# A change to a kernel

A Trainium2 kernel in Tile. Each change is traced through the code before it is run; then its result is given, and at the end why.

## The inputs

From the reference program:

~~~python
D_MODEL = 1024
BATCH = 1
SEQ = 512
DEPTH = 2
CHUNK = 64
N_META = 16
Q_BLOCK = 128
EPS = 1e-6
N_BRANCH = 4
CONV_W = D_MODEL // 4
CONV_K = 3
MLSTM_HEADS = 4
MLSTM_HEAD_DIM = D_MODEL // 16
MLSTM_W = MLSTM_HEADS * MLSTM_HEAD_DIM
S5_GROUP_CH = 16
S5_W = D_MODEL // 4
S5_GROUPS = S5_W // S5_GROUP_CH
S5_STATE = 64
S5_DT_MIN = 1e-3
S5_DT_MAX = 1e-1
S5_C_SCALE = 0.5
MLA_HEADS = 8
MLA_NOPE = 64
MLA_ROPE = 32
MLA_V = 64
MLA_Q_LORA = 3 * D_MODEL // 8
MLA_KV_LORA = D_MODEL // 4
ROPE_THETA = 10000.0
MLA_W = MLA_HEADS * MLA_V
BRANCH_WIDTHS = (CONV_W, MLSTM_W, S5_W, MLA_W)
MIX_W = CONV_W + MLSTM_W + S5_W + MLA_W
D_FF = 4 * D_MODEL
IN_SPLITS = (
    N_BRANCH * D_MODEL,
    CONV_W, CONV_W, CONV_W,
    MLSTM_W, MLSTM_W, MLSTM_W, MLSTM_W,
    MLSTM_HEADS, MLSTM_HEADS,
    S5_W,
    MLA_Q_LORA, MLA_KV_LORA, MLA_ROPE,
)
IN_W = sum(IN_SPLITS)
kernel_name = "chunk_causal_gated_hybrid_encoder"
~~~

The reference program's inputs, by name, type and shape:

~~~text
x: float32 [1, 512, 1024]
meta: float32 [16, 1024]
norm_gains: float32 [2, 4, 1024]
w_in: float32 [2, 1024, 6824]
conv_w: float32 [2, 3, 256]
mlstm_gate_b: float32 [2, 8]
mlstm_norm: float32 [2, 256]
s5_a_re: float32 [2, 16, 64]
s5_a_im: float32 [2, 16, 64]
s5_log_step: float32 [2, 16]
s5_b_re: float32 [2, 16, 64, 16]
s5_b_im: float32 [2, 16, 64, 16]
s5_c_re: float32 [2, 16, 16, 64]
s5_c_im: float32 [2, 16, 16, 64]
s5_d: float32 [2, 256]
s5_glu: float32 [2, 256, 512]
mla_q_norm: float32 [2, 384]
mla_kv_norm: float32 [2, 256]
mla_w_uq: float32 [2, 384, 768]
mla_w_ukv: float32 [2, 256, 1024]
w_branch: float32 [2, 1280, 1024]
w_out: float32 [2, 1024, 1024]
mlp_w1: float32 [2, 1024, 4096]
mlp_w2: float32 [2, 4096, 1024]
~~~

## The kernel

This version passes the check below. Parts that the changes do not touch are left out, as marked.

~~~python
import math
from contextlib import ExitStack
import numpy as np
import concourse.bass as bass
import concourse.tile as tile
from concourse import mybir
from concourse._compat import with_exitstack
F32 = mybir.dt.float32
F32R = mybir.dt.float32r
I32 = mybir.dt.int32
AF = mybir.ActivationFunctionType
ALU = mybir.AluOpType
AX = mybir.AxisListType
DEPTH = 2
D = 1024
META = 16
T = 528
TS = (0, 16, 144, 272, 400, 528)
CUT = 272
HALF = ((0, CUT), (CUT, T))
LAST = ((META, CUT), (CUT, T))
EPS = 1e-6
NEG = -1e30
NC = 132
TWO_PI_1 = 6.28125
TWO_PI_2 = 0.0019353071795864769
MAGIC = 12582912.0
SC = 96 ** -0.5
U_IN = 0
U_UKV = U_IN + 54
U_GLU = U_UKV + 2
U_BR = U_GLU + 1
U_OUT = U_BR + 10
U_W1 = U_OUT + 8
U_W2 = U_W1 + 32
NU = U_W2 + 32
U_UQ = NU
RAW = 3
NHALF = 16
HSZ = 8 * CUT
P_NG, P_CW, P_GB, P_MN = 0, 32, 38, 39
P_ARE, P_AIM, P_LS = 41, 49, 57
P_QN, P_KN, P_DT = 65, 68, 70
NPAR = 78
C_ID, C_TRI, C_MASK, C_BONE = 0, 128, 256, 260
NCST = 262
class Model:
    GRAIN = 16
    def __init__(self):
        self.base, self.seen, self.rings = {}, {}, {}
    def opened(self, t, tag, bufs):
        ring = self.rings.setdefault(tag, [])
        at = 0.0
        if len(ring) >= bufs:
            at = float(self.seen[ring.pop(0)][1].max())
        ring.append(t.name)
        w = math.prod(t.shape[1:])
        self.seen[t.name] = (w, np.full((2, 4, -(-w // self.GRAIN)), at))
    def cells(self, ap):
        m = self.seen.get(ap.name)
        if m is None:
            return None
        dims = [tuple(d) for d in ap.ap]
        p0, f0 = divmod(ap.offset, m[0])
        span = sum((n - 1) * s for s, n in dims[1:])
        g = self.GRAIN
        return m[1][:, p0 // 32:(p0 + dims[0][1] - 1) // 32 + 1, f0 // g:(f0 + span) // g + 1]
    def issue(self, eng, cost, out, ins, lat, fresh=True):
        o, t = self.cells(out), eng.t
        cs = [c for c in map(self.cells, ins) if c is not None]
# ... lines 71 to 80 left out
        self.last = max(self.last, eng.t + lat)
    last = 0.0
class Pool:
    def __init__(self, pool, bufs, model):
        self.pool, self.bufs, self.model = pool, bufs, model
    def tile(self, shape, dtype, tag=None, name=None, bufs=None):
        bufs = bufs or self.bufs
        k = {} if tag is None else {"tag": tag, "bufs": bufs}
        t = self.pool.tile(shape, dtype, name=name, **k)
        self.model.opened(t, tag or name, bufs)
        return t
class Engine:
    def __init__(self, eng, model, cost, note):
        self.eng, self.model, self.cost, self.note, self.t = eng, model, cost, note, 0.0
    def __getattr__(self, name):
        f = getattr(self.eng, name)
        def call(*a, **k):
            out = k.get("out", a[0] if a else None)
            ins = [x for x in a[1:] + tuple(k.values()) if hasattr(x, "offset") and x is not out]
            n = math.prod((k["in_"] if name == "tensor_reduce" else out).shape[1:])
            self.model.issue(self, self.cost(name, n), out, ins, 0.13)
            i = f(*a, **k)
            if self.note:
                self.note(i)
            return i
        return call
class Tensor:
    def __init__(self, eng, model, note):
        self.eng, self.model, self.note, self.t = eng, model, note, 0.0
    def matmul(self, out, lhsT, rhs, start, stop):
        n = math.prod(rhs.shape[1:])
        cost = 0.006 + max(0.21, n / 600.0) if rhs.dtype == F32 else 0.002 + max(0.053, n / 2400.0)
        self.model.issue(self, cost, out, (lhsT, rhs), 0.21, start)
        i = self.eng.matmul(out, lhsT=lhsT, rhs=rhs, start=start, stop=stop)
        if self.note:
            self.note(i)
    def transpose(self, out, in_, identity):
        self.model.issue(self, 0.11, out, (in_, identity), 0.21)
        i = self.eng.transpose(out, in_, identity)
        if self.note:
            self.note(i)
def dve_cost(name, n):
    if name == "reciprocal":
        return 0.07 + 0.0062 * n
    return 0.07 + n * (0.00065 if name in ("tensor_copy", "tensor_scalar") else 0.00104)
def act_cost(name, n):
    return 0.09 + 0.00083 * n
@with_exitstack
def trunk(ctx, tc, xT, wall, wuq, par, s5bc, cst, rot, augq, augk, out, dbg=None):
    nc = tc.nc
    note = getattr(dbg, "note", None)
    model = Model()
    PE = Tensor(nc.tensor, model, note)
    V = Engine(nc.vector, model, dve_cost, note)
    S = Engine(nc.scalar, model, act_cost, note)
    def pool(name, bufs, **k):
        return Pool(ctx.enter_context(tc.tile_pool(name=name, bufs=bufs, **k)), bufs, model)
    cp = pool(name="cp", bufs=1)
    big = pool(name="big", bufs=1)
    wraw = pool(name="wraw", bufs=RAW)
    whi = pool(name="whi", bufs=3)
    wlo = pool(name="wlo", bufs=3)
    tp = pool(name="tp", bufs=2)
    wk = pool(name="wk", bufs=5)
    sm = pool(name="sm", bufs=2)
# ... lines 146 to 148 left out
    dr = ctx.enter_context(tc.tile_pool(name="dr", bufs=1, space=bass.MemoryType.DRAM))
    ctx.enter_context(tc.manual_schedule())
    def mm_t():
        return mmp.tile([128, 512], F32, tag="mm", name="mm")
    def mx_t():
        return mxp.tile([128, 512], F32, tag="mx", name="mx")
    def ac_t():
        return acp.tile([128, 512], F32, tag="ac", name="ac")
    def wk_t():
        return wk.tile([128, T], F32, tag="wk", name="wk")
    def tq():
        return tp.tile([128, CUT], F32, tag="tq", name="tq", bufs=6)
    def gt_t():
        return tp.tile([128, CUT], F32, tag="gt", name="gt", bufs=2)
    def acc_t(n):
        return tp.tile([128, CUT], F32, tag="acc", name="acc", bufs=3)[:, :n]
    free = list(range(NHALF))
    class Half:
        def __init__(self):
            assert free, "no half arena is free"
            self.id = free.pop(0)
            self.t = big.tile([128, HSZ], F32, tag=f"H{self.id}", name=f"H{self.id}")
        def v(self, o, a, n):
            return self.t[:, o:o + a * n].rearrange("p (a n) -> p a n", n=n)
        def free(self):
            free.append(self.id)
    def release(*hs):
        for h in hs:
            for x in (h.hs if hasattr(h, "hs") else [h]):
                x.free()
    class Wide:
        def __init__(self):
            self.hs = [Half(), Half()]
            self.t = [h.v(0, 4, T) for h in self.hs]
        def at(self, m, c0, c1):
            return self.t[m // 4][:, m % 4, c0:c1]
    class Tok:
        def __init__(self):
            self.hs = [Half(), Half()]
            self.t = [h.v(0, 8, b - a) for h, (a, b) in zip(self.hs, HALF)]
        def at(self, m, c0, c1):
            i = c0 // CUT
            return self.t[i][:, m, c0 - HALF[i][0]:c1 - HALF[i][0]]
    def flat(ap):
        return lambda m, c0, c1: ap[:, m, c0:c1]
    def r(ap):
        return ap.bitcast(F32R)
    cs = cp.tile([128, NCST], F32, name="cs")
    pr = cp.tile([128, DEPTH, NPAR], F32, name="pr")
    ones = cp.tile([128, 128], F32, name="ones")
    zeros = cp.tile([4, 1], F32, name="zeros")
    ident = cs[:, C_ID:C_ID + 128]
    tri = cs[:, C_TRI:C_TRI + 128]
    pk = cp.tile([128, T], F32, name="pk")
    hspill = dr.tile([128, 8, T], F32, name="hspill")
    def tt(out, a, b, op):
        V.tensor_tensor(out=out, in0=a, in1=b, op=op)
    def ts(out, a, s1, op0, s2=None, op1=None):
        if op1 is None:
            V.tensor_scalar(out=out, in0=a, scalar1=s1, scalar2=None, op0=op0)
        else:
            V.tensor_scalar(out=out, in0=a, scalar1=s1, scalar2=s2, op0=op0, op1=op1)
    def stt(out, a, s, b, op0, op1):
        V.scalar_tensor_tensor(out=out, in0=a, scalar=s, in1=b, op0=op0, op1=op1)
    def act(out, a, func, **k):
        S.activation(out=out, in_=a, func=func, **k)
    def copy(out, a, scale=1.0):
        act(out, a, AF.Copy, scale=scale)
    def vcopy(out, a):
        V.tensor_copy(out, a)
    def split(hi, lo, x):
        copy(r(hi), x)
        tt(r(lo), x, hi, ALU.subtract)
    def rsqrt(v, n, rows=128):
        y = sm.tile([128, 8], F32, tag="rs_y", name="rs_y", bufs=4)[:rows, :n]
        t = sm.tile([128, 8], F32, tag="rs_t", name="rs_t")[:rows, :n]
        ts(y.bitcast(I32), v.bitcast(I32), 1, ALU.logical_shift_right)
        ts(y.bitcast(I32), y.bitcast(I32), -1.0, ALU.mult, float(0x5F3759DF), ALU.add)
        for _ in range(3):
            tt(t, y, y, ALU.mult)
            stt(t, t, -0.5, v, ALU.mult, ALU.mult)
            stt(y, t, 1.5, y, ALU.add, ALU.mult)
        return y
    def exp_exact(out, x, shape):
        def w(tag):
            t = sm.tile([128, 20], F32, tag=tag, name=tag, bufs=1)
            return t[:, :math.prod(shape)].rearrange("p (a b) -> p a b", b=shape[1])
        xc, k, q, p2 = w("ex_x"), w("ex_k"), w("ex_q"), w("ex_p")
        ts(xc, x, -87.0, ALU.max, 88.0, ALU.min)
        ts(k, xc, 1.4426950408889634, ALU.mult, MAGIC, ALU.add)
        ts(k, k, MAGIC, ALU.subtract)
        stt(xc, k, -0.693145751953125, xc, ALU.mult, ALU.add)
        stt(xc, k, -1.42860677e-06, xc, ALU.mult, ALU.add)
        ts(q, xc, 1.0 / 5040, ALU.mult)
        for f in (720.0, 120.0, 24.0, 6.0, 2.0, 1.0):
            stt(q, q, 1.0 / f, xc, ALU.add, ALU.mult)
        ts(p2.bitcast(I32), k, 127.0, ALU.add, 8388608.0, ALU.mult)
        stt(out, q, 1.0, p2, ALU.add, ALU.mult)
    def chunks_of(n):
        return [(0, 0), (128, 0)] + ([(n - 128, 384 - n)] if n > 256 else [])
    def col_sums(acc, n):
        ps = mx_t()
        ch = chunks_of(n)
        for i, (o, _) in enumerate(ch):
            PE.matmul(ps[:, i:i + 1], lhsT=acc[:, o:o + 128], rhs=ones[:, 0:1], start=True, stop=True)
        return ps[:, :len(ch)]
    def rows_of(y, n):
        dg = tq()
        pb = mx_t()
        for i, (o, skip) in enumerate(chunks_of(n)):
            a, b = o + skip, o + 128
            ts(dg[:, a:b], ident[:, skip:], y[:, i:i + 1], ALU.mult)
        for i, (o, skip) in enumerate(chunks_of(n)):
            a, b = o + skip, o + 128
            PE.matmul(pb[:, a:b], lhsT=ones, rhs=dg[:, a:b], start=True, stop=True)
        return pb[:, :n]
    def sumsq(acc, src, first, scale=1.0):
        if first:
            act(acc, src, AF.Square, scale=scale)
        else:
            sq = tq()[:, :acc.shape[1]]
            act(sq, src, AF.Square, scale=scale)
            tt(acc, acc, sq, ALU.add)
    def rnorm(acc, n, inv):
        ps = col_sums(acc, n)
        m = ps.shape[1]
        v = sm.tile([128, 4], F32, tag="cn_v", name="cn_v")[:, :m]
        ts(v, ps, inv, ALU.mult, EPS, ALU.add)
        return rsqrt(v, m)
    def prod(ps, terms, first=True, fin=True):
        n = len(terms)
        for i, (wh, wl, xh, xl) in enumerate(terms):
            PE.matmul(ps, lhsT=wh, rhs=xh, start=(first and i == 0), stop=False)
            PE.matmul(ps, lhsT=wh, rhs=xl, start=False, stop=False)
            PE.matmul(ps, lhsT=wl, rhs=xh, start=False, stop=(fin and i == n - 1))
    def terms(w, off, nk, xh, xl, c0, c1):
        hi, lo = w
        return [(hi[:, off + k * 128:off + k * 128 + 128], lo[:, off + k * 128:off + k * 128 + 128],
                 r(xh(k, c0, c1)), r(xl(k, c0, c1))) for k in range(nk)]
    gens = []
    SLACK = 2.5
    def spawn(g):
        e = [g, 0.0]
        gens.append(e)
        return e
    def step(e):
        model.last = PE.t
        try:
            x = next(e[0])
            e[1] = {0: PE.t, "w": PE.t + 0.01}.get(x, max(V.t, S.t) + 0.3)
        except StopIteration:
            gens.remove(e)
    def tick():
        while True:
            ran = False
            for e in list(gens):
                if e in gens and e[1] <= PE.t and max(V.t, S.t) < PE.t + SLACK:
                    step(e)
                    ran = True
            if not ran:
                return
    def drain(*es):
        while any(e in gens for e in es):
            PE.t = max(PE.t, min(e[1] for e in es if e in gens))
            for e in es:
                if e in gens:
                    step(e)
            for e in list(gens):
                if e not in es and e[1] <= PE.t:
                    step(e)
    order, extra = [], {}
    for l in range(DEPTH):
        def br(b, u):
            return sum([[U_IN + 22 + b * 8 + m] + ([u + m // 4] if m % 4 == 0 else []) for m in range(8)], [])
# ... lines 323 to 331 left out
    ptr = [0, 0, 0]
    def load():
        if ptr[0] < len(order):
            l_, u = order[ptr[0]]
            ap, n = (wuq[l_, u - U_UQ], 768) if u >= U_UQ else (wall[l_, u], 1024)
            raw = wraw.tile([128, 1024], F32, tag="raw", name="raw")
            nc.sync.dma_start(out=raw[:, :n], in_=ap)
            raws[ptr[0]] = (raw, n)
            ptr[0] += 1
    def cut():
        raw, n = raws.pop(ptr[1])
        key = order[ptr[1]]
        if key in extra:
            hi, lo = extra.pop(key)
        else:
            hi = whi.tile([128, 1024], F32R, tag="hi", name="hi")
            lo = wlo.tile([128, 1024], F32R, tag="lo", name="lo")
        copy(hi[:, :n], raw[:, :n])
        tt(lo[:, :n], raw[:, :n], hi[:, :n].bitcast(F32), ALU.subtract)
        units[ptr[1]] = (hi, lo)
        ptr[1] += 1
        load()
    def W(l_, u):
        assert order[ptr[2]] == (l_, u), (order[ptr[2]], l_, u)
        while ptr[1] <= min(ptr[2] + 1, len(order) - 1):
            cut()
        ptr[2] += 1
        return units.pop(ptr[2] - 1)
    def place(keys):
        hs = []
        for i in range(0, len(keys), 2):
            a, b = Half(), Half()
            hs += [a, b]
            for j, key in enumerate(keys[i:i + 2]):
                extra[key] = (r(a.t[:, j * 1024:j * 1024 + 1024]), r(b.t[:, j * 1024:j * 1024 + 1024]))
        return hs
    def gain(l, gi, m):
        return pr[:, l, P_NG + gi * 8 + m:P_NG + gi * 8 + m + 1]
    def scaled(l, gi, m, h, XH, XL, c0, c1):
        a, hi = h.at(m, c0, c1), XH.at(m, c0, c1)
        copy(r(hi), a, scale=gain(l, gi, m))
        stt(r(XL.at(m, c0, c1)), a, gain(l, gi, m), hi, ALU.mult, ALU.subtract)
    def stat_cols(h, c0, c1):
        acc = acc_t(c1 - c0)
        for m in range(8):
            sumsq(acc, h.at(m, c0, c1), m == 0)
            if m % 2:
                yield 0
        yield
        y = rnorm(acc, c1 - c0, 1.0 / D)
        yield
        return y
    def stat_rows(h, c0, c1, R):
        y = yield from stat_cols(h, c0, c1)
        copy(R[:, c0:c1], rows_of(y, c1 - c0))
    def stat_keep(h, c0, c1, keep):
        y = yield from stat_cols(h, c0, c1)
        vcopy(keep[:, :y.shape[1]], y)
    def chain(l, gi, h, y, acc, c0, c1, keep=None, nxt=None, then=None, store=False):
        n = c1 - c0
        if keep is None:
            rr = rnorm(acc, n, 1.0 / D)
        else:
            ps = col_sums(acc, n)
            m = ps.shape[1]
            q = sm.tile([128, 4], F32, tag="ch_q", name="ch_q")[:, :m]
            v = sm.tile([128, 4], F32, tag="ch_v", name="ch_v")[:, :m]
            tt(q, keep[:, :m], keep[:, :m], ALU.mult)
            stt(v, ps, 1.0 / D, q, ALU.mult, ALU.mult)
            tt(v, v, q, ALU.mult)
            ts(v, v, EPS, ALU.add)
            rr = rsqrt(v, m)
            tt(rr, rr, q, ALU.mult)
        yield
        P = rows_of(rr, n)
        yield 0
        for m in range(8):
            t = tq()[:, :n]
            a = h.at(m, c0, c1)
            stt(t, y.at(m, c0, c1), gain(l, gi, m), P, ALU.mult, ALU.mult)
            tt(a, a, t, ALU.add)
            if nxt:
                scaled(nxt[0], nxt[1], m, h, nxt[2], nxt[3], c0, c1)
            if store:
                nc.sync.dma_start(out=out[:, m, c0 - META:c1 - META], in_=a)
            yield 0
        if then:
            yield from then
    def conv(l, c, u, cb, yh, yl):
        yield
        y = wk_t()
        def cw(k):
            return pr[:, l, P_CW + c * 3 + k:P_CW + c * 3 + k + 1]
        ts(y, u[:, 0:T], cw(0), ALU.mult)
        stt(y, u[:, 1:T + 1], cw(1), y, ALU.mult, ALU.add)
        stt(y, u[:, 2:T + 2], cw(2), y, ALU.mult, ALU.add)
        tt(y, y, cb, ALU.mult)
        split(yh[:, c], yl[:, c], y)
        if dbg and l == 0:
            dbg(f"conv{c}", y)
    def s20(tag):
        return sm.tile([128, 5, 4], F32, tag=tag, name=tag, bufs=1)
    def spread(col, nq, nqt):
        rl = tq()[0:nq, :128 * nqt]
        vcopy(rl.rearrange("p (t d) -> p t d", d=64), col.unsqueeze(2).to_broadcast([nq, 2 * nqt, 64]))
        pb = mx_t()
        for t in range(nqt):
            PE.matmul(pb[:, t * 128:t * 128 + nq], lhsT=rl[:, t * 128:t * 128 + 128],
                      rhs=ident[0:nq, 0:nq], start=True, stop=True)
        return pb
    def mlstm(l, last, qk, vo, ym_h, ym_l, ready):
# ... lines 443 to 458 left out
        V.reciprocal(out=z, in_=z)
# ... lines 460 to 469 left out
        for hi_, (c0, c1) in enumerate(HALF):
# ... lines 471 to 480 left out
        V.tensor_tensor_scan(out=Mr, data0=zeros.to_broadcast([4, T]), data1=Gr, initial=0.0,
                             op0=ALU.add, op1=ALU.max)
# ... lines 483 to 519 left out
        def tail(num, den, q0, q1, p):
# ... lines 521 to 523 left out
            ab = sm.tile([128, 8], F32, tag="m_ab", name="m_ab")[0:nq, :2 * nqt]
            dc = sm.tile([128, 8], F32, tag="m_dc", name="m_dc")[0:nq, :2 * nqt]
# ... lines 526 to 537 left out
            for s0, n, h1 in parts:
# ... lines 539 to 545 left out
                for t in range(nt):
                    PE.matmul(pc[0:nq, t * 2:t * 2 + 2], lhsT=sq[:, t * 128:t * 128 + nq],
                              rhs=cs[:, C_BONE:C_BONE + 2], start=True, stop=True)
                v = sm.tile([128, 4], F32, tag="m_v", name="m_v")[0:nq, :2 * nt]
                ts(v, pc[0:nq, :2 * nt], 1.0 / 64, ALU.mult, EPS, ALU.add)
                rr = rsqrt(v, 2 * nt, nq)
                pb2 = spread(rr, nq, nt)
                y = tq()[:, :n]
                stt(y, h1, pr[:, l, P_MN + p:P_MN + p + 1], pb2[:, :n], ALU.mult, ALU.mult)
                split(ym_h[:, p, s0:s0 + n], ym_l[:, p, s0:s0 + n], y)
                if dbg and l == 0 and s0 == 272:
# ... lines 557 to 581 left out
        for st in steps:
# ... lines 583 to 595 left out
            for i in range(2):
# ... lines 597 to 600 left out
                if s0 == k0:
                    o = min(128, n)
                    if kt == 0:
                        md = tp.tile([16, 16], F32, tag="md", name="md")
# ... lines 605 to 617 left out
        while any(t in gens for t in tails):
# ... lines 619 to 621 left out
    def s5_params():
        def p16(nm):
            sp[nm] = cp.tile([128, DEPTH, 8], F32, name=f"s5_{nm}")
            return sp[nm]
        dt, mag, th, k, co, si, t1, t2 = (p16(x) for x in ("dt", "mag", "th", "k", "co", "si", "t1", "t2"))
        are, aim = pr[:, :, P_ARE:P_ARE + 8], pr[:, :, P_AIM:P_AIM + 8]
# ... lines 628 to 642 left out
        lre = sp["lre"] = cp.tile([128, 4, DEPTH, 8], F32, name="s5_lre")
        lim = sp["lim"] = cp.tile([128, 4, DEPTH, 8], F32, name="s5_lim")
        rre = sp["rre"] = cp.tile([128, 3, DEPTH, 8], F32, name="s5_rre")
        rim = sp["rim"] = cp.tile([128, 3, DEPTH, 8], F32, name="s5_rim")
        def cmul(ore, oim, are, aim, bre, bim):
            tt(t1, are, bre, ALU.mult)
            tt(t2, aim, bim, ALU.mult)
            tt(ore, t1, t2, ALU.subtract)
            tt(t1, are, bim, ALU.mult)
            tt(t2, aim, bre, ALU.mult)
            tt(oim, t1, t2, ALU.add)
# ... lines 654 to 666 left out
        V.reciprocal(out=den, in_=den)
# ... lines 668 to 682 left out
    def a3(t, o, a, n):
        return t[:, o:o + a * n].rearrange("p (a n) -> p a n", n=n)
    def s5_group(l, gp, u4, yt, ready, fill):
        p0 = gp * 4
        while len(free) < 4:
            yield "w"
        hs = [Half() for _ in range(4)]
        A1, A2, B1, B2 = (h.t for h in hs)
# ... lines 691 to 704 left out
        def p16(o):
            return a3(bc, o, 4, 16)
        def kq(t, o, k):
            return t[:, o:o + k * 64].rearrange("p (k a n) -> p k a n", a=4, n=16)
        def lam(t, k):
            return t[:, 0:k, l, p0:p0 + 4].unsqueeze(3).to_broadcast([128, k, 4, 16])
        def cm(ore, oim, are, aim, lre, lim, t1, t2):
            tt(t1, are, lre, ALU.mult)
            tt(t2, aim, lim, ALU.mult)
            tt(ore, t1, t2, ALU.subtract)
            tt(t1, are, lim, ALU.mult)
            tt(t2, aim, lre, ALU.mult)
            tt(oim, t1, t2, ALU.add)
# ... lines 718 to 833 left out
    def s5(l, su, yt, hsu, out_hl, ready):
        if l == 0:
            yield from s5_params()
        while not free:
            yield "w"
        hu = Half()
        u4 = a3(hu.t, 0, 8, NC)
        u4g = u4.rearrange("p (g a) c -> p g a c", g=2)
        def fill():
            for tau in range(4):
                for a in range(4):
                    src = su[32 * a:32 * a + 32].rearrange("p g (c t) -> p g c t", t=4)[:, :, :, tau]
                    f = copy if a % 2 else vcopy
                    f(u4g[32 * tau:32 * tau + 32, :, a, :], src)
                yield 0
        for gp in range(2):
            yield from s5_group(l, gp, u4, yt, ready, fill)
        release(hu)
        if dbg and l == 0:
            dbg("s5y", yt[:, 0])
        while not free:
            yield "w"
        h = Half()
        yh, yl = h.v(0, 2, T), h.v(2 * T, 2, T)
        for m in range(2):
            split(yh[:, m], yl[:, m], yt[:, m])
            yield 0
        release(hsu)
        out_hl.append((h, yh, yl))
    def lora_norm(l, raw, his, los, gcol, inv, halves):
        for c0, c1 in halves:
            acc = acc_t(c1 - c0)
            for i, t in enumerate(raw):
                sumsq(acc, t[:, c0:c1], i == 0)
            yield
            R = rows_of(rnorm(acc, c1 - c0, inv), c1 - c0)
            for i, t in enumerate(raw):
                xn = tq()[:, :c1 - c0]
                stt(xn, t[:, c0:c1], pr[:, l, gcol + i:gcol + i + 1], R, ALU.mult, ALU.mult)
                split(his[:, i, c0:c1], los[:, i, c0:c1], xn)
            yield
    def rope(src, p0, np_, c0, c1, cosT, sinT):
        n = c1 - c0
        sw, t1 = tq()[p0:p0 + np_, :n], tq()[p0:p0 + np_, :n]
        V.stream_shuffle(sw, src, mask=list(range(16, 32)) + list(range(16)))
        tt(t1, src, cosT[p0:p0 + np_, c0:c1], ALU.mult)
        tt(sw, sw, sinT[p0:p0 + np_, c0:c1], ALU.mult)
        return t1, sw
    def mla_attn(last, q3, k3_, vv, yq_h, yq_l):
        steps = [(p, j) for p in range(4) for j in range(1 if last else 0, 5)]
        ot = [None]
        def scores(p, j):
# ... lines 886 to 897 left out
            mxv = sm.tile([128, 4], F32, tag="a_mx", name="a_mx")[0:nq]
# ... lines 899 to 905 left out
            sums = sm.tile([128, 4], F32, tag="a_sm", name="a_sm")[0:nq]
# ... lines 907 to 919 left out
        def flip(p, j, Ps):
            nq = TS[j + 1] - TS[j]
            ptm = mx_t()
            tm = tp.tile([16, 256], F32, tag="tm", name="tm").rearrange("p (i n) -> p i n", n=128)
# ... lines 924 to 959 left out
        for st in steps + [None, None]:
# ... lines 961 to 963 left out
            yield
            a = scores(*st) if st is not None else None
            yield
    nc.sync.dma_start(out=pr, in_=par)
    h3 = Wide()
    load()
    for c0, c1 in HALF:
        for m in range(8):
            nc.sync.dma_start(out=h3.at(m, c0, c1), in_=xT[:, m, c0:c1])
        if c0 == 0:
            nc.sync.dma_start(out=cs, in_=cst)
            for _ in range(RAW - 1):
                load()
    V.memset(ones, 1.0)
    V.memset(zeros, 0.0)
    XH, XL = Tok(), Tok()
    R = tp.tile([128, T], F32, tag="R", name="R", bufs=1)
    stats = []
    for c0, c1 in HALF:
        for m in range(8):
            scaled(0, 0, m, h3, XH, XL, c0, c1)
        stats.append(spawn(stat_rows(h3, c0, c1, R)))
    keep = [cp.tile([128, 4], F32, name=f"keep{i}") for i in range(2)]
    chains = []
    for l in range(DEPTH):
        last = l == DEPTH - 1
        QH = LAST if last else HALF
        xh, xl = XH.at, XL.at
        pend = []
        def flush(n):
            while len(pend) > n or (pend and stats[pend[0][0]] not in gens):
                c, f = pend.pop(0)
                drain(stats[c])
                f()
        first = [15, 16] + list(range(15))
        LAG = 6
        lagh = place([(l, U_IN + first[j]) for j in range(3, LAG + 1)])
# ... lines 1001 to 1005 left out
        def take(lst):
            if not lst:
                lst.append(Half())
            return lst[0]
        def evac(i, ps, c0, c1):
            n = c1 - c0
            Rr = R[:, c0:c1]
            if i >= 15:
                tt(su[:, i - 15, c0:c1], ps, Rr, ALU.mult)
            elif i == 0:
                tt(pk[:, c0:c1], ps, Rr, ALU.mult)
                ts(pk[:, c0:c1], pk[:, c0:c1], pr[:, l, P_GB:P_GB + 1], ALU.add)
            elif i <= 4:
                d = take(hq).v(0, 4, T)[:, i - 1, c0:c1]
                if i <= 2:
                    tt(d, ps, Rr, ALU.mult)
                else:
                    stt(d, ps, 0.125, Rr, ALU.mult, ALU.mult)
            elif i <= 8:
                d = take(hvo).v(0, 4, T)[:, i - 5, c0:c1]
                tt(d, ps, Rr, ALU.mult)
                if i > 6:
                    act(d, d, AF.Tanh, scale=0.5)
                    ts(d, d, 0.5, ALU.mult, 0.5, ALU.add)
            else:
                c, k = (i - 9) // 3, (i - 9) % 3
                cc, cb = (take(hct).v(0, 4, T)[:, 2 * c + x, c0:c1] for x in range(2))
                u = take(hcu).v(0, 2, T + 2)
                if i == 9 and c0 == 0:
                    V.memset(u[:, :, 0:2], 0.0)
                if k == 0:
                    tt(cc, ps, Rr, ALU.mult)
                    tt(cc, cc, Rr, ALU.mult)
                elif k == 1:
                    tt(u[:, c, 2 + c0:2 + c1], ps, cc, ALU.mult)
                else:
                    tt(cb, ps, Rr, ALU.mult)
            done[i] += 1
        def unit(w, i, c):
            c0, c1 = HALF[c]
            ps = mm_t()[:, :c1 - c0]
            prod(ps, terms(w, 0, 8, xh, xl, c0, c1))
            pend.append((c, lambda: evac(i, ps, c0, c1)))
            flush(2)
            tick()
        s5_out = []
        e_s5 = spawn(s5(l, su, yt, hsu, s5_out, lambda: done[15] == 2 and done[16] == 2))
        hym = None
        ws = []
        for j in range(LAG):
            ws.append(W(l, U_IN + first[j]))
            unit(ws[j], first[j], 0)
        if l:
            drain(chain_b)
        for j in range(LAG):
            unit(ws[j], first[j], 1)
        e_cv, e_ml = [], None
        for j in range(LAG, 17):
# ... lines 1064 to 1066 left out
            if j == LAG:
                flush(0)
                release(*lagh)
                if l:
                    release(*chains)
                    for i in range(2):
                        nc.sync.dma_start(out=hspill[:, 4 * i:4 * i + 4], in_=h3.t[i])
                release(h3)
            if first[j] == 8:
                flush(0)
# ... lines 1077 to 1091 left out
        def gate(w, dst_of):
            for i, (c0, c1) in enumerate(QH):
                ps = mm_t()[:, :c1 - c0]
                prod(ps, terms(w, 0, 8, xh, xl, c0, c1))
                g = dst_of(i)
                tt(g, ps, R[:, c0:c1], ALU.mult)
                act(g, g, AF.Tanh, scale=0.5)
                tick()
# ... lines 1100 to 1151 left out
        raw = [wk_t() for _ in range(5)]
# ... lines 1153 to 1192 left out
        for c0, c1 in HALF:
# ... lines 1194 to 1207 left out
        hi, lo = W(l, U_UKV + 1)
# ... lines 1209 to 1232 left out
        h3 = Wide()
        for i in range(2):
            nc.sync.dma_start(out=h3.t[i], in_=(hspill if l else xT)[:, 4 * i:4 * i + 4])
        MH, ML = Tok(), Tok()
        for c0, c1 in QH:
            for m in range(8):
                split(MH.at(m, c0, c1), ML.at(m, c0, c1), mg.at(m, c0, c1))
        release(mg)
        Y = Wide()
        accs = [acc_t(c1 - c0) for c0, c1 in QH]
        lagh = place([(l, U_OUT + m) for m in range(4, 8)])
        def outp(m, c, w):
            c0, c1 = QH[c]
            ps = mm_t()[:, :c1 - c0]
            prod(ps, terms(w, 0, 8, MH.at, ML.at, c0, c1))
            copy(Y.at(m, c0, c1), ps, scale=0.5)
            sumsq(accs[c], ps, m == 0, scale=0.5)
            tick()
        XH, XL = Tok(), Tok()
        xh, xl = XH.at, XL.at
        def to_mlp(c):
            c0, c1 = QH[c]
            return chain(l, 1, h3, Y, accs[c], c0, c1, nxt=(l, 2, XH, XL),
                         then=stat_keep(h3, c0, c1, keep[c]))
        ws = []
        for m in range(8):
            ws.append(W(l, U_OUT + m))
            outp(m, 0, ws[m])
            if m < 4:
                outp(m, 1, ws[m])
        ea = spawn(to_mlp(0))
        for m in range(4, 8):
            outp(m, 1, ws[m])
        drain(ea)
        release(MH, ML, *lagh)
        eb = spawn(to_mlp(1))
        hid = [(Tok(), Tok())]
        lagh = place([(l, U_W1 + m) for m in range(3, LAG + 1)])
        def up(m, c, w):
            c0, c1 = QH[c]
            n = c1 - c0
            ps = mm_t()[:, :n]
            prod(ps, terms(w, 0, 8, xh, xl, c0, c1))
            hh, hl = hid[m % 16 // 8]
            t = gt_t()[:, :n]
            act(t, ps, AF.Relu)
            hi = hh.at(m % 8, c0, c1)
            act(r(hi), t, AF.Square)
            tt(t, t, t, ALU.mult)
            tt(r(hl.at(m % 8, c0, c1)), t, hi, ALU.subtract)
            tick()
        ws = []
        for m in range(LAG):
            ws.append(W(l, U_W1 + m))
            up(m, 0, ws[m])
        drain(eb)
        for m in range(LAG):
            up(m, 1, ws[m])
        for m in range(LAG, 16):
            w = W(l, U_W1 + m)
            if m == 8:
                release(Y, *lagh)
# ... lines 1295 to 1297 left out
        FF = Wide()
        def down(d, m, c, w, first=True, fin=True, ps=None):
            c0, c1 = QH[c]
            n = c1 - c0
            ps = ps if ps is not None else mm_t()[:, :n]
            for kg in range(2):
                prod(ps, terms(w[kg], 0, 8, hid[kg][0].at, hid[kg][1].at, c0, c1), kg == 0, kg == 1)
            a = FF.at(m, c0, c1)
            if d == 0:
                copy(a, ps)
            else:
                tt(a, ps, a, ALU.add)
                sumsq(accs[c], a, m == 0)
            tick()
# ... lines 1312 to 1320 left out
        lagh = place([(l, U_W2 + 16 + u) for u in range(12, 16)])
        accs = [acc_t(c1 - c0) for c0, c1 in QH]
        ws = []
        for m in range(8):
            ws.append([W(l, U_W2 + 16 + m * 2 + kg) for kg in range(2)])
            down(1, m, 0, ws[m])
            if m < 5:
                down(1, m, 1, ws[m])
        for hh in hid:
            for t in hh:
                t.hs[0].free()
        if not last:
            XH, XL = Tok(), Tok()
            xh, xl = XH.at, XL.at
            R = tp.tile([128, T], F32, tag="R", name="R", bufs=1)
            def to_next(c):
                c0, c1 = QH[c]
                return chain(l, 3, h3, FF, accs[c], c0, c1, keep=keep[c], nxt=(l + 1, 0, XH, XL))
        else:
            def to_next(c):
                c0, c1 = QH[c]
                return chain(l, 3, h3, FF, accs[c], c0, c1, keep=keep[c], store=True)
        ea = spawn(to_next(0))
        for m in range(5, 8):
            down(1, m, 1, ws[m])
        for hh in hid:
            for t in hh:
                t.hs[1].free()
        release(*lagh)
        drain(ea)
        eb = spawn(to_next(1))
        if last:
            drain(eb)
        else:
            chains = [FF]
            stats = [spawn(stat_rows(h3, c0, c1, R)) for c0, c1 in QH[:1]]
            def second():
                while eb in gens:
                    yield "w"
                yield from stat_rows(h3, *QH[1], R)
            stats.append(spawn(second()))
            chain_b = eb
def pack(i):
    f = np.float32
    xm = np.concatenate([i["meta"], i["x"][0]], axis=0)
# ... lines 1366 to 1368 left out
    L = w_in.shape[0]
    z = lambda *s: np.zeros(s, f)
    g0, c0, m0, mi0, mf0, su0, cq0, kv0, kr0 = 0, 4096, 4864, 5888, 5892, 5896, 6152, 6536, 6792
# ... lines 1372 to 1378 left out
    def units(w, km, mt):
        return w.reshape(L, km, 128, mt, 128).transpose(0, 3, 2, 1, 4).reshape(L, mt, 128, km * 128)
    def group(u, n):
        L_, m, p, c = u.shape
        return u.reshape(L_, m // n, n, p, c).transpose(0, 1, 3, 2, 4).reshape(L_, m // n, p, n * c)
# ... lines 1384 to 1398 left out
    def fm(v, n):
        return v.reshape(L, n, 128).transpose(2, 0, 1)
    def gp(v):
        return v.reshape(L, 8, 2, 64).transpose(2, 3, 0, 1).reshape(128, L, 8)
    def gph(v):
        return v.reshape(L, 2, 4, 2, 64, 16).transpose(0, 1, 3, 4, 2, 5).reshape(L, 2, 128, 64)
# ... lines 1405 to 1419 left out
    inv = (np.float32(10000.0) ** (-np.arange(0, 32, 2, dtype=f) / f(32))).astype(f)
    ang = np.arange(T, dtype=f)[:, None] * inv[None, :]
    cos, sin = np.cos(ang).astype(f).T, np.sin(ang).astype(f).T
    a["rot"] = np.stack([np.tile(np.concatenate([cos, cos]), (4, 1)),
                         np.tile(np.concatenate([-sin, sin]), (4, 1))])
# ... lines 1425 to 1437 left out
_INS = ("xT", "wall", "wuq", "par", "s5bc", "cst", "rot", "augq", "augk")
def kernel(**inputs):
# ... lines 1440 to 1444 left out
    for name in _INS:
        a = np.ascontiguousarray(packed[name])
        arrays[f"in_{name}"] = a
        args.append(nc.dram_tensor(f"in_{name}", a.shape, mybir.dt.from_np(a.dtype), kind="ExternalInput").ap())
    args.append(nc.dram_tensor("out_y", (128, 8, 512), F32, kind="ExternalOutput").ap())
# ... lines 1450 to 1455 left out
~~~

## The check

Each version is built for the chip and then run in the instruction-level simulator with its race detector on. The run must end, and the outputs must be finite and agree with the reference within bounds. A version can fail by a data race, a semaphore race, a deadlock, NaN or inf, wrong values, a read of memory that it has not written, or a refusal by the build. The simulator fills memory that was never written with NaN and refuses most reads of bytes that still belong to an earlier tile. Tile gives a tile its slot at its first write; tiles of one tag take their slots in the order in which the code first writes them, while other ready work may be reordered; a deadlock over slots is found when the kernel is built. The race detector takes semaphore waits and drains, with what follows from them, as order. Queue order serves between TensorE's matmuls and transposes, except in the row-tile case below; on another engine it does not order a compute instruction's write after an earlier compute instruction's read, whatever the distance. It also counts as data races, when nothing orders them, two engines on one PSUM bank and 32-partition quadrant, reads included; two matmuls from different row tiles of one tiling mode into one bank and quadrant; and two Pool instructions in which different Q7 cores both read or both write the same 16 partitions, the cores being counted from each operand's start partition. A wait on an engine's compute instruction covers its earlier compute instructions. Most reads of SBUF or PSUM bytes last written under another tensor's name are refused, padding included.

## Change 1, to the kernel above

~~~diff
--- before.py
+++ after.py
@@ -221,13 +221,17 @@
         tt(r(lo), x, hi, ALU.subtract)
     def rsqrt(v, n, rows=128):
         y = sm.tile([128, 8], F32, tag="rs_y", name="rs_y", bufs=4)[:rows, :n]
-        t = sm.tile([128, 8], F32, tag="rs_t", name="rs_t")[:rows, :n]
+        t = sm.tile([128, 8], F32, tag="rs_t", name="rs_t", bufs=4)[:rows, :n]
         ts(y.bitcast(I32), v.bitcast(I32), 1, ALU.logical_shift_right)
         ts(y.bitcast(I32), y.bitcast(I32), -1.0, ALU.mult, float(0x5F3759DF), ALU.add)
+        yield 0
         for _ in range(3):
             tt(t, y, y, ALU.mult)
+            yield 0
             stt(t, t, -0.5, v, ALU.mult, ALU.mult)
+            yield 0
             stt(y, t, 1.5, y, ALU.add, ALU.mult)
+            yield 0
         return y
     def exp_exact(out, x, shape):
         def w(tag):
@@ -272,15 +276,28 @@
     def rnorm(acc, n, inv):
         ps = col_sums(acc, n)
         m = ps.shape[1]
-        v = sm.tile([128, 4], F32, tag="cn_v", name="cn_v")[:, :m]
+        v = sm.tile([128, 4], F32, tag="cn_v", name="cn_v", bufs=4)[:, :m]
         ts(v, ps, inv, ALU.mult, EPS, ALU.add)
-        return rsqrt(v, m)
+        return (yield from rsqrt(v, m))
     def prod(ps, terms, first=True, fin=True):
         n = len(terms)
-        for i, (wh, wl, xh, xl) in enumerate(terms):
-            PE.matmul(ps, lhsT=wh, rhs=xh, start=(first and i == 0), stop=False)
-            PE.matmul(ps, lhsT=wh, rhs=xl, start=False, stop=False)
-            PE.matmul(ps, lhsT=wl, rhs=xh, start=False, stop=(fin and i == n - 1))
+        for i, t in enumerate(terms):
+            triple(ps, t, first and i == 0, fin and i == n - 1)
+            if i % 4 == 3:
+                tick()
+    def triple(ps, term, first, fin):
+        wh, wl, xh, xl = term
+        PE.matmul(ps, lhsT=wh, rhs=xh, start=first, stop=False)
+        PE.matmul(ps, lhsT=wh, rhs=xl, start=False, stop=False)
+        PE.matmul(ps, lhsT=wl, rhs=xh, start=False, stop=fin)
+    def sweep(pss, ws, xh, xl, c0, c1):
+        ts_ = [terms(w, 0, 8, xh, xl, c0, c1) for w in ws]
+        for k in range(8):
+            for ps, t in zip(pss, ts_):
+                triple(ps, t[k], k == 0, k == 7)
+            tick()
+    def banks(n):
+        return [mm_t()[:, :n] for _ in range(3)] + [ac_t()[:, :n]]
     def terms(w, off, nk, xh, xl, c0, c1):
         hi, lo = w
         return [(hi[:, off + k * 128:off + k * 128 + 128], lo[:, off + k * 128:off + k * 128 + 128],
@@ -295,7 +312,7 @@
         model.last = PE.t
         try:
             x = next(e[0])
-            e[1] = {0: PE.t, "w": PE.t + 0.01}.get(x, max(V.t, S.t) + 0.3)
+            e[1] = {0: PE.t, "w": PE.t + 0.01}.get(x, model.last)
         except StopIteration:
             gens.remove(e)
     def tick():
@@ -308,7 +325,10 @@
             if not ran:
                 return
     def drain(*es):
+        spins = 0
         while any(e in gens for e in es):
+            spins += 1
+            assert spins < 100000, "side work is stuck"
             PE.t = max(PE.t, min(e[1] for e in es if e in gens))
             for e in es:
                 if e in gens:
@@ -357,6 +377,9 @@
             cut()
         ptr[2] += 1
         return units.pop(ptr[2] - 1)
+    def ahead(n):
+        if ptr[1] < min(ptr[2] + n, len(order)):
+            cut()
     def place(keys):
         hs = []
         for i in range(0, len(keys), 2):
@@ -371,26 +394,26 @@
         a, hi = h.at(m, c0, c1), XH.at(m, c0, c1)
         copy(r(hi), a, scale=gain(l, gi, m))
         stt(r(XL.at(m, c0, c1)), a, gain(l, gi, m), hi, ALU.mult, ALU.subtract)
-    def stat_cols(h, c0, c1):
+    def squares(h, c0, c1):
         acc = acc_t(c1 - c0)
         for m in range(8):
             sumsq(acc, h.at(m, c0, c1), m == 0)
             if m % 2:
                 yield 0
         yield
-        y = rnorm(acc, c1 - c0, 1.0 / D)
+        return acc
+    def stat_rows(acc, c0, c1, R):
+        y = yield from rnorm(acc, c1 - c0, 1.0 / D)
         yield
-        return y
-    def stat_rows(h, c0, c1, R):
-        y = yield from stat_cols(h, c0, c1)
         copy(R[:, c0:c1], rows_of(y, c1 - c0))
     def stat_keep(h, c0, c1, keep):
-        y = yield from stat_cols(h, c0, c1)
+        acc = yield from squares(h, c0, c1)
+        y = yield from rnorm(acc, c1 - c0, 1.0 / D)
         vcopy(keep[:, :y.shape[1]], y)
-    def chain(l, gi, h, y, acc, c0, c1, keep=None, nxt=None, then=None, store=False):
+    def chain(l, gi, h, y, acc, c0, c1, keep=None, nxt=None, stat=False, store=False, then=None):
         n = c1 - c0
         if keep is None:
-            rr = rnorm(acc, n, 1.0 / D)
+            rr = yield from rnorm(acc, n, 1.0 / D)
         else:
             ps = col_sums(acc, n)
             m = ps.shape[1]
@@ -398,25 +421,41 @@
             v = sm.tile([128, 4], F32, tag="ch_v", name="ch_v")[:, :m]
             tt(q, keep[:, :m], keep[:, :m], ALU.mult)
             stt(v, ps, 1.0 / D, q, ALU.mult, ALU.mult)
+            yield 0
             tt(v, v, q, ALU.mult)
+            yield 0
             ts(v, v, EPS, ALU.add)
-            rr = rsqrt(v, m)
+            yield 0
+            rr = yield from rsqrt(v, m)
             tt(rr, rr, q, ALU.mult)
         yield
         P = rows_of(rr, n)
         yield 0
-        for m in range(8):
-            t = tq()[:, :n]
-            a = h.at(m, c0, c1)
-            stt(t, y.at(m, c0, c1), gain(l, gi, m), P, ALU.mult, ALU.mult)
-            tt(a, a, t, ALU.add)
-            if nxt:
-                scaled(nxt[0], nxt[1], m, h, nxt[2], nxt[3], c0, c1)
-            if store:
-                nc.sync.dma_start(out=out[:, m, c0 - META:c1 - META], in_=a)
+        new = acc_t(n) if stat else None
+        held = {}
+        for m in range(10):
+            if m < 8:
+                held[m] = tq()[:, :n]
+                stt(held[m], y.at(m, c0, c1), gain(l, gi, m), P, ALU.mult, ALU.mult)
+            if 0 < m < 9:
+                a = h.at(m - 1, c0, c1)
+                tt(a, a, held.pop(m - 1), ALU.add)
+                if nxt:
+                    copy(r(nxt[2].at(m - 1, c0, c1)), a, scale=gain(nxt[0], nxt[1], m - 1))
+                if stat:
+                    if m > 1:
+                        held["s"] = tq()[:, :n]
+                    act(held["s"] if m > 1 else new, a, AF.Square)
+                if store:
+                    nc.sync.dma_start(out=out[:, m - 1, c0 - META:c1 - META], in_=a)
+            if m > 1 and nxt:
+                stt(r(nxt[3].at(m - 2, c0, c1)), h.at(m - 2, c0, c1), gain(nxt[0], nxt[1], m - 2),
+                    nxt[2].at(m - 2, c0, c1), ALU.mult, ALU.subtract)
+            if 1 < m < 9 and stat:
+                tt(new, new, held["s"], ALU.add)
             yield 0
         if then:
-            yield from then
+            then(new)
     def conv(l, c, u, cb, yh, yl):
         yield
         y = wk_t()
@@ -548,7 +587,7 @@
                               rhs=cs[:, C_BONE:C_BONE + 2], start=True, stop=True)
                 v = sm.tile([128, 4], F32, tag="m_v", name="m_v")[0:nq, :2 * nt]
                 ts(v, pc[0:nq, :2 * nt], 1.0 / 64, ALU.mult, EPS, ALU.add)
-                rr = rsqrt(v, 2 * nt, nq)
+                rr = yield from rsqrt(v, 2 * nt, nq)
                 pb2 = spread(rr, nq, nt)
                 y = tq()[:, :n]
                 stt(y, h1, pr[:, l, P_MN + p:P_MN + p + 1], pb2[:, :n], ALU.mult, ALU.mult)
@@ -684,7 +723,7 @@
         return t[:, o:o + a * n].rearrange("p (a n) -> p a n", n=n)
     def s5_group(l, gp, u4, yt, ready, fill):
         p0 = gp * 4
-        while len(free) < 4:
+        while len(free) < (4 if gp else 7):
             yield "w"
         hs = [Half() for _ in range(4)]
         A1, A2, B1, B2 = (h.t for h in hs)
@@ -866,7 +905,7 @@
             for i, t in enumerate(raw):
                 sumsq(acc, t[:, c0:c1], i == 0)
             yield
-            R = rows_of(rnorm(acc, c1 - c0, inv), c1 - c0)
+            R = rows_of((yield from rnorm(acc, c1 - c0, inv)), c1 - c0)
             for i, t in enumerate(raw):
                 xn = tq()[:, :c1 - c0]
                 stt(xn, t[:, c0:c1], pr[:, l, gcol + i:gcol + i + 1], R, ALU.mult, ALU.mult)
@@ -966,33 +1005,40 @@
             yield
     nc.sync.dma_start(out=pr, in_=par)
     h3 = Wide()
-    load()
-    for c0, c1 in HALF:
+    for c, (c0, c1) in enumerate(HALF):
         for m in range(8):
             nc.sync.dma_start(out=h3.at(m, c0, c1), in_=xT[:, m, c0:c1])
-        if c0 == 0:
+            if m % 4 == 0 and not c:
+                load()
+        if not c:
+            load()
             nc.sync.dma_start(out=cs, in_=cst)
-            for _ in range(RAW - 1):
-                load()
     V.memset(ones, 1.0)
     V.memset(zeros, 0.0)
     XH, XL = Tok(), Tok()
-    R = tp.tile([128, T], F32, tag="R", name="R", bufs=1)
-    stats = []
-    for c0, c1 in HALF:
+    keep = [cp.tile([128, 4], F32, name=f"keep{i}") for i in range(2)]
+    stats = [None, None]
+    def rows_then(c, c0, c1):
+        def then(acc):
+            stats[c] = spawn(stat_rows(acc, c0, c1, R))
+        return then
+    def start(c, c0, c1):
         for m in range(8):
             scaled(0, 0, m, h3, XH, XL, c0, c1)
-        stats.append(spawn(stat_rows(h3, c0, c1, R)))
-    keep = [cp.tile([128, 4], F32, name=f"keep{i}") for i in range(2)]
-    chains = []
+            yield 0
+        acc = yield from squares(h3, c0, c1)
+        stats[c] = spawn(stat_rows(acc, c0, c1, R))
+    R = tp.tile([128, T], F32, tag="R", name="R", bufs=1)
+    chains = [spawn(start(c, *HALF[c])) for c in range(2)]
     for l in range(DEPTH):
         last = l == DEPTH - 1
         QH = LAST if last else HALF
         xh, xl = XH.at, XL.at
         pend = []
         def flush(n):
-            while len(pend) > n or (pend and stats[pend[0][0]] not in gens):
+            while len(pend) > n or (pend and stats[pend[0][0]] and stats[pend[0][0]] not in gens):
                 c, f = pend.pop(0)
+                drain(chains[c])
                 drain(stats[c])
                 f()
         first = [15, 16] + list(range(15))
@@ -1048,16 +1094,24 @@
             pend.append((c, lambda: evac(i, ps, c0, c1)))
             flush(2)
             tick()
+        def begin(c):
+            c0, c1 = HALF[c]
+            drain(chains[c])
+            pss = banks(c1 - c0)
+            sweep(pss, ws, xh, xl, c0, c1)
+            for j in range(4):
+                pend.append((c, lambda j=j: evac(first[j], pss[j], c0, c1)))
+            flush(4 if c == 0 else 0)
         s5_out = []
         e_s5 = spawn(s5(l, su, yt, hsu, s5_out, lambda: done[15] == 2 and done[16] == 2))
         hym = None
-        ws = []
-        for j in range(LAG):
+        ws = [W(l, U_IN + first[j]) for j in range(4)]
+        begin(0)
+        for j in range(4, LAG):
             ws.append(W(l, U_IN + first[j]))
             unit(ws[j], first[j], 0)
-        if l:
-            drain(chain_b)
-        for j in range(LAG):
+        begin(1)
+        for j in range(4, LAG):
             unit(ws[j], first[j], 1)
         e_cv, e_ml = [], None
         for j in range(LAG, 17):
@@ -1068,7 +1122,7 @@
                 flush(0)
                 release(*lagh)
                 if l:
-                    release(*chains)
+                    release(FF)
                     for i in range(2):
                         nc.sync.dma_start(out=hspill[:, 4 * i:4 * i + 4], in_=h3.t[i])
                 release(h3)
@@ -1240,7 +1294,7 @@
         release(mg)
         Y = Wide()
         accs = [acc_t(c1 - c0) for c0, c1 in QH]
-        lagh = place([(l, U_OUT + m) for m in range(4, 8)])
+        lagh = place([(l, U_OUT + m) for m in range(5, 8)])
         def outp(m, c, w):
             c0, c1 = QH[c]
             ps = mm_t()[:, :c1 - c0]
@@ -1252,41 +1306,53 @@
         xh, xl = XH.at, XL.at
         def to_mlp(c):
             c0, c1 = QH[c]
-            return chain(l, 1, h3, Y, accs[c], c0, c1, nxt=(l, 2, XH, XL),
-                         then=stat_keep(h3, c0, c1, keep[c]))
+            return chain(l, 1, h3, Y, accs[c], c0, c1, nxt=(l, 2, XH, XL))
         ws = []
         for m in range(8):
             ws.append(W(l, U_OUT + m))
             outp(m, 0, ws[m])
-            if m < 4:
+            if m < 5:
                 outp(m, 1, ws[m])
         ea = spawn(to_mlp(0))
-        for m in range(4, 8):
+        for m in range(5, 8):
+            ahead(3)
             outp(m, 1, ws[m])
-        drain(ea)
         release(MH, ML, *lagh)
         eb = spawn(to_mlp(1))
         hid = [(Tok(), Tok())]
         lagh = place([(l, U_W1 + m) for m in range(3, LAG + 1)])
         def up(m, c, w):
             c0, c1 = QH[c]
-            n = c1 - c0
-            ps = mm_t()[:, :n]
+            ps = mm_t()[:, :c1 - c0]
             prod(ps, terms(w, 0, 8, xh, xl, c0, c1))
+            relu2(m, c, ps)
+            tick()
+        def relu2(m, c, ps):
+            c0, c1 = QH[c]
             hh, hl = hid[m % 16 // 8]
-            t = gt_t()[:, :n]
+            t = gt_t()[:, :c1 - c0]
             act(t, ps, AF.Relu)
             hi = hh.at(m % 8, c0, c1)
             act(r(hi), t, AF.Square)
             tt(t, t, t, ALU.mult)
             tt(r(hl.at(m % 8, c0, c1)), t, hi, ALU.subtract)
-            tick()
-        ws = []
-        for m in range(LAG):
+        def begin_up(c):
+            c0, c1 = QH[c]
+            pss = banks(c1 - c0)
+            sweep(pss, ws, xh, xl, c0, c1)
+            for m in range(4):
+                relu2(m, c, pss[m])
+        ws = [W(l, U_W1 + m) for m in range(4)]
+        drain(ea)
+        spawn(stat_keep(h3, *QH[0], keep[0]))
+        begin_up(0)
+        for m in range(4, LAG):
             ws.append(W(l, U_W1 + m))
             up(m, 0, ws[m])
         drain(eb)
-        for m in range(LAG):
+        spawn(stat_keep(h3, *QH[1], keep[1]))
+        begin_up(1)
+        for m in range(4, LAG):
             up(m, 1, ws[m])
         for m in range(LAG, 16):
             w = W(l, U_W1 + m)
@@ -1324,7 +1390,7 @@
         for m in range(8):
             ws.append([W(l, U_W2 + 16 + m * 2 + kg) for kg in range(2)])
             down(1, m, 0, ws[m])
-            if m < 5:
+            if m < 6:
                 down(1, m, 1, ws[m])
         for hh in hid:
             for t in hh:
@@ -1333,33 +1399,28 @@
             XH, XL = Tok(), Tok()
             xh, xl = XH.at, XL.at
             R = tp.tile([128, T], F32, tag="R", name="R", bufs=1)
+            stats = [None, None]
             def to_next(c):
                 c0, c1 = QH[c]
-                return chain(l, 3, h3, FF, accs[c], c0, c1, keep=keep[c], nxt=(l + 1, 0, XH, XL))
+                return chain(l, 3, h3, FF, accs[c], c0, c1, keep=keep[c], nxt=(l + 1, 0, XH, XL),
+                             stat=True, then=rows_then(c, c0, c1))
         else:
             def to_next(c):
                 c0, c1 = QH[c]
                 return chain(l, 3, h3, FF, accs[c], c0, c1, keep=keep[c], store=True)
-        ea = spawn(to_next(0))
-        for m in range(5, 8):
+        chains = [spawn(to_next(0))]
+        for m in range(6, 8):
+            if not last:
+                ahead(3)
             down(1, m, 1, ws[m])
         for hh in hid:
             for t in hh:
                 t.hs[1].free()
         release(*lagh)
-        drain(ea)
-        eb = spawn(to_next(1))
-        if last:
-            drain(eb)
-        else:
-            chains = [FF]
-            stats = [spawn(stat_rows(h3, c0, c1, R)) for c0, c1 in QH[:1]]
-            def second():
-                while eb in gens:
-                    yield "w"
-                yield from stat_rows(h3, *QH[1], R)
-            stats.append(spawn(second()))
-            chain_b = eb
+        if not last:
+            ahead(3)
+        chains.append(spawn(to_next(1)))
+    drain(*chains)
 def pack(i):
     f = np.float32
     xm = np.concatenate([i["meta"], i["x"][0]], axis=0)
~~~

### Trace

1. The diff in order.
- `rsqrt` becomes a generator; `rs_t` goes from 2 to 4 slots.
- `rnorm` becomes a generator; `cn_v` goes from 2 to 4.
- `prod` calls `tick()` after each fourth term; `triple`, `sweep` and `banks` are new (three `mm` tiles, one `ac`).
- `step` takes `model.last` for a bare yield; `drain` counts spins; `ahead` is new.
- `stat_cols` is split into `squares` and a caller's `rnorm`; `chain` is skewed over ten trips and may sum squares into a new `acc`.
- The mLSTM tail and `lora_norm` use `yield from`; the first S5 group waits for 7 free halves.
- Prologue: load order and `start` generators; `flush` drains the chain as well.
- `begin` and `begin_up` sweep four weights; places and limits move (4 to 5, 5 to 6); the two chains of each residual step may overlap.

2. Generator conversions. Printed callers of `rnorm` are `stat_rows`, `stat_keep`, `chain` and `lora_norm`; all use `yield from`. Printed callers of `rsqrt` are `rnorm`, `chain` and the tail; the tail's `nq` still goes to `rows`. `rows_of((yield from rnorm(...)), ...)` is evaluated before its matmuls. No printed caller receives a generator object as an operand.

3. `tick()` within `prod`. Could a generator be re-entered? `unit`, `gate`, `outp`, `up` and `down` are run by the main line, so a tick there steps only suspended generators. Could side matmuls spoil the open sum? Each PSUM tile is `[128, 512]` F32, 2048 bytes, a whole bank; the start flag clears bits in one bank only, as the Trainium skill's PSUM page says. Side work uses other tiles, hence other banks. Calls in left-out generator lines cannot be judged.

4. `sweep`. With `pss` of four banks, k=0 starts each bank's group, k=3 continues, k=7 stops each. `zip(pss, ts_)` in `begin(1)` pairs four tiles with the first four of six weights. The lambda binds `j=j`, and c0, c1 belong to that call of `begin`. All groups get 8 × 3 products.

5. Slots of `mm`. `begin(0)` leaves at most four pending (three `mm`, one `ac`) through `flush(4 if c == 0 else 0)`. Then `unit(ws[4], ...)` takes another `mm` before `flush(2)`. Could that write wait for an evacuation traced later, which itself waits for R? With four `mm` slots there is a free one. With three it would matter only if `stats[0]` were unfinished after the sweep. The sweep issues 96 matmuls of about 0.115 µs, some 11 µs, with eight ticks; the statistic needs roughly fifteen short vector operations and two small matmul sets. After it ends, `flush` pops every c=0 entry. The pool's declaration is left out, so a small risk stands. At `begin(1)` the earlier `flush(2)` has drained `stats[0]` and the loop empties c=0, so no old tile is pending.

6. `flush` with `stats[c]` None. `drain(chains[c])` precedes `drain(stats[c])`, and both `start` and `then(new)` set `stats[c]` before their generator ends. For layer 1, `stats = [None, None]` is rebound before the chains are spawned, and `rows_then` reads the same variable and the new R. No None is drained.

7. `chain` by hand. m=0 allocates `held[0]`. m=1 makes `held[1]`, adds `held[0]` to block 0, writes hi of block 0 and squares into `new`. m=2 adds block 1, squares it into `held["s"]`, writes lo of block 0, adds `held["s"]` to `new`. m=5 does block 4 and lo of block 3. m=8 adds block 7 and lo of block 6; m=9 writes lo of block 7 only. `new` receives blocks 0 to 7. Lo reads h after its update and the hi already written. The values match the old order of work.

8. Slots of `tq` (6), `acc` (3), `ch_q` and `ch_v` (2). One chain holds one `held` over a yield, and three tiles within a step. With the other chain's held tile that is four of six. For `acc`: `accs[1]` lives until chain 1's `col_sums`; chain 0's `new` and chain 1's `new` follow. `accs[0]` is already read when `new` 0 opens, so three suffice. Two chains use two `ch_q` and two `ch_v`. Slots come from a free pool, so a chain that lags holds only its own.

9. `mx` slots. Two chains may each hold a `P` over yields, where formerly `drain(ea)` allowed one. `stat_rows` for chain 0 starts after its `P` is last read, so a third taker coexists with one held `P`. During `chain` 1's `col_sums`, one `P` is held plus a brief tile. Two slots cover this, though the pool's size is left out.

10. `m_v`, pool default 2. `v` now lives through the three rounds of `rsqrt`, over yields. Could three tails be in it at once? A third `ts(v, ...)` would wait on V for reads traced later on V: a slot deadlock. How many tails run together is in left-out lines (mlstm, tail), as is the use of `m_ab` and `m_dc`, also two slots. This stays open. `rs_y`, `rs_t` and `cn_v` have four; the printed pairs of chains and statistics need two.

11. Weights. After `W`, `ptr[1] = ptr[2] + 1`; `ahead(3)` permits two more cuts. At the end of U_OUT, m=5, 6, 7 sit in `extra`, and the three `whi` slots take U_W1+0, +1, +2; `place` then covers +3 to +6, and U_W1+3 has not been cut. At W2, u=12 to 15 (m=6, 7) are in `extra` while m=5, formerly deferred, is run at once, so whi serves next-layer units 0, 1, 2. Prologue loads: m=0, m=4, then one more, three for `RAW = 3`. The counts agree.

12. Halves. At `begin(0)` in layer 0: h3 2, XH and XL 4, lagh 4, presumably hsu 1 and hu 1, giving 12 and 4 free. With the old limit a faster S5 could take all four before `hq`; the limit 7 prevents it. After j=LAG, lagh and h3 return: XH, XL, hsu, hu, hq are 7, leaving 9, so the group can begin. Layer 1 adds FF (2): 15 with hq, still within 16, and FF returns at j=LAG.

13. Lifetimes of removed drains. `release(MH, ML, *lagh)` follows every `outp`. `drain(ea)` now precedes `begin_up(0)`, which first reads XH; `drain(eb)` precedes `begin_up(1)`. `release(FF)` and the `hspill` store follow `flush(0)` after `begin(0)` and `begin(1)` drained both chains. `stat_keep` is not drained, but sixteen W1 units and the W2 phase lie between its spawn and the read of `keep`. The final `drain(*chains)` emits the last stores.

14. `step`. A bare yield with no issue now gives PE.t. In the printed generators each bare yield follows work or has an end, and waits use "w", so `tick` moves on. The unseen mLSTM wait cannot be judged.

15. Weighing. Sums, weight slots and halves close on printed lines. The open points are slot pressure in `m_v`, `mm` and `mx`, whose deciding lines are left out; any failure there would be a deadlock found at build. The riskiest new access is the matmul on `mm` after `begin(0)`, closed by the flush emptying c=0 once `stats[0]` ends. The forecast is a pass.

Verdict before the run: it passes the check (chance of passing: 68 in 100).

### Result

The version passed the check.

## Why change 1 passed

A near version deadlocked:

~~~text
DeadlockException: Deadlock detected!
Tile hi_7498 (needed by I-7500, InstActivation from kernel.py::102) is waiting for a slot of tag 'hi' (without tag= or offset=, a tile's tag is its name) of pool 'whi' (bufs=3); all of that tag's slots are held by hi_7350, hi_7385, hi_7463.
Tile raw_7502 (needed by I-7503, InstDMACopy from kernel.py::358) is waiting for a slot of tag 'raw' (without tag= or offset=, a tile's tag is its name) of pool 'wraw' (bufs=3); all of that tag's slots are held by raw_7354, raw_7389, raw_7467.
If the tiles on a line above must be live at the same time, raise bufs= for their tag or give some of them another tag.
  line 1510, in kernel: with tile.TileContext(nc) as tc:
~~~

From that version to this one:

~~~diff
--- before.py
+++ after.py
@@ -378,6 +378,7 @@
         ptr[2] += 1
         return units.pop(ptr[2] - 1)
-    def ahead():
-        cut()
+    def ahead(n):
+        if ptr[1] < min(ptr[2] + n, len(order)):
+            cut()
     def place(keys):
         hs = []
@@ -1315,5 +1316,5 @@
         ea = spawn(to_mlp(0))
         for m in range(5, 8):
-            ahead()
+            ahead(3)
             outp(m, 1, ws[m])
         release(MH, ML, *lagh)
@@ -1411,5 +1412,5 @@
         for m in range(6, 8):
             if not last:
-                ahead()
+                ahead(3)
             down(1, m, 1, ws[m])
         for hh in hid:
@@ -1418,5 +1419,5 @@
         release(*lagh)
         if not last:
-            ahead()
+            ahead(3)
         chains.append(spawn(to_next(1)))
     drain(*chains)
~~~

The easiest place to break is the weight run-ahead in the output projection. After `W`, `ptr[1]` is `ptr[2] + 1`, so `U_W1 + 0` is already cut when the loop over m=5, 6, 7 begins. `if ptr[1] < min(ptr[2] + n, len(order)):` with `ahead(3)` lets m=5 and m=6 cut `U_W1 + 1` and `+ 2`, and makes m=7 cut nothing. Three `hi` tiles fill three slots. `U_W1 + 3` is cut only after `place([(l, U_W1 + m) for m in range(3, LAG + 1)])`, so it goes into a half.

The near version's third `ahead()`, at m=7, cut a fourth W1 unit. The message shows it: `hi_7498` waits while `hi_7350`, `hi_7385`, `hi_7463` hold all slots. Likely these are `U_W1 + 0` to `+ 3`: one cut plus one `outp` without side work makes 35 ids, and two of the three gaps are 35. The holders' last reads are traced after the blocked activation, in `begin_up(1)`, behind chain copies on the same engine. The `raw_7502` wait follows likewise: likely `raw_7354` is what the blocked copy reads.

The deciding rule is the message's: a tile waits while its tag's slots are all held.

On a chip. No chip run of this version is shown, and a pass in the simulator leaves that open.

The trace in hindsight. Step 11 decided it: two more cuts, three `whi` slots, and `U_W1 + 3` left for `place`. Recounted, its figures hold, the three prologue loads included.

Step 13 is false in "sixteen W1 units": `U_W2 = U_W1 + 32` gives 32 W1 units. Its conclusion stands.

Step 15 named the `mm` write after `begin(0)` as riskiest; the near run broke at the weight slots instead. The pass settles the doubts on `m_v`, `mm` and `mx` for this build. Steps 5, 9 and 10 rested on left-out pool sizes or loops, step 12 guessed that `hsu` is one half, and steps 3 and 14 left unseen generator lines open.

To carry over. When a change cuts weights ahead of use, count the cuts against the tag's slots, and check that any unit meant for other storage is not cut before the line that assigns that storage.
